# A change to a kernel

A Trainium2 kernel in Tile. Each change is traced through the code before it is run; then its result is given, and at the end why.

## The inputs

From the reference program:

~~~python
D_MODEL = 2048
BATCH = 1
SEQ = 1024
DEPTH = 1
HEAD_DIM = 128
N_Q_HEADS = 8
N_KV_HEADS = 2
GQA_GROUP = N_Q_HEADS // N_KV_HEADS
ATTN_WIDTH = N_Q_HEADS * HEAD_DIM
KV_WIDTH = N_KV_HEADS * HEAD_DIM
WINDOW = 128
BLOCK = 128
SPAN = BLOCK + 2 * WINDOW
N_BUCKETS = 32
MAX_DISTANCE = 128
POOL_SIZES = (2, 4, 8, 16)
N_POOL_GROUPS = len(POOL_SIZES)
POOL_WIDTH = D_MODEL // 2
POOL_GROUP_WIDTH = POOL_WIDTH // N_POOL_GROUPS
SPLIT_WIDTHS = (ATTN_WIDTH, KV_WIDTH, KV_WIDTH, ATTN_WIDTH, POOL_WIDTH, POOL_WIDTH)
SPLIT_POINTS = tuple(int(s) for s in np.cumsum(SPLIT_WIDTHS)[:-1])
IN_WIDTH = int(sum(SPLIT_WIDTHS))
N_BRANCHES = 2
EPS = 1e-6
NEG_INF = -1e30
kernel_name = "hybrid_swa_pool_gated_encoder"
_drawn_inputs = setup_inputs
def setup_inputs(seed: int = 0) -> dict:
    key = jax.random.key(seed)
    ks = jax.random.split(key, 18)
    D = D_MODEL
    nrm = lambda k, shape, s: jax.random.normal(k, shape, jnp.float32) * s
    return {
        "x": nrm(ks[0], (BATCH, SEQ, D), 1.0),
        "c": nrm(ks[1], (BATCH, D), 1.0),
        "rel_bias_table": nrm(ks[2], (N_BUCKETS, N_Q_HEADS), 0.5),
        "w_ada": nrm(ks[3], (DEPTH, D, 3 * D), 0.1 * D ** -0.5),
        "b_ada": nrm(ks[4], (DEPTH, 3 * D), 0.02),
        "pre_norm_g": 1.0 + nrm(ks[5], (DEPTH, D), 0.05),
        "post_norm_g": 1.0 + nrm(ks[6], (DEPTH, D), 0.05),
        "w_in": nrm(ks[7], (DEPTH, D, IN_WIDTH), D ** -0.5),
        "attn_sink": nrm(ks[8], (DEPTH, N_Q_HEADS), 0.5),
        "w_pool_group": nrm(ks[9], (DEPTH, N_POOL_GROUPS, POOL_GROUP_WIDTH, POOL_GROUP_WIDTH),
                            POOL_GROUP_WIDTH ** -0.5),
        "pool_scale": 1.0 + nrm(ks[10], (DEPTH, POOL_WIDTH), 0.1),
        "w_branch_attn": nrm(ks[11], (DEPTH, ATTN_WIDTH, D), ATTN_WIDTH ** -0.5),
        "w_branch_pool": nrm(ks[12], (DEPTH, POOL_WIDTH, D), POOL_WIDTH ** -0.5),
        "w_merge": nrm(ks[13], (DEPTH, D, N_BRANCHES * D), D ** -0.5),
        "b_merge": nrm(ks[14], (DEPTH, N_BRANCHES * D), 0.02),
        "w_out": nrm(ks[15], (DEPTH, D, D), D ** -0.5),
    }
def setup_inputs(seed=0):
    import zlib
    import numpy as np
    out = dict(_drawn_inputs(seed))
    spreads = {}
    factors = {'rel_bias_table': 8.0,
     'b_ada': 2.788,
     'pre_norm_g': 8.0,
     'post_norm_g': 8.0,
     'attn_sink': 8.0,
     'pool_scale': 8.0,
     'w_branch_attn': 5.722,
     'b_merge': 37.48}
    for name, (base, spread) in spreads.items():
        noise = np.random.default_rng([zlib.crc32(name.encode()), seed]).standard_normal(out[name].shape)
        drawn = base * np.exp(spread * noise) if base else spread * noise
        out[name] = __import__('jax').numpy.asarray(drawn.astype(out[name].dtype))
    for name, factor in factors.items():
        out[name] = (out[name] * factor).astype(out[name].dtype)
    return out
~~~

## The kernel

This version passes the check below. Parts that the changes do not touch are left out, as marked.

~~~python
import math
from collections import deque
from contextlib import ExitStack
import numpy as np
import concourse.bass as bass
import concourse.tile as tile
from concourse import mybir
from concourse.masks import make_identity
from concourse._compat import with_exitstack
F32 = mybir.dt.float32
F32R = mybir.dt.float32r
AF = mybir.ActivationFunctionType
ALU = mybir.AluOpType
AX = mybir.AxisListType
PSUM = bass.MemoryType.PSUM
DRAM = bass.MemoryType.DRAM
P = 128
S = 1024
D = 2048
KT = D // P
NH = 8
NKV = 2
GQA = NH // NKV
SPAN = 384
LINE = 512
NB = S // P
EPS = 1e-6
NEG = -1e30
POOLS = (2, 4, 8, 16)
COL_Q, COL_K, COL_V, COL_GA, COL_U, COL_GP = 0, 1024, 1280, 1536, 2560, 3584
HALF = KT // 2
SEEDED = ("z0", "z1")
MOVING = ("B11", "T3", "T2", "B21", "T4", "T1", "B22")
@with_exitstack
def encoder_layer(ctx: ExitStack, tc: tile.TileContext, x, c, table, w_ada, b_ada, pre_g,
# ... lines 36 to 42 left out
    def pool(name, bufs=1, **kw):
        return tc.tile_pool(name=name, bufs=bufs, reuse_waits="tile", **kw)
    const = ctx.enter_context(pool("const"))
    big = ctx.enter_context(pool("big", 56))
    wp = ctx.enter_context(pool("wpool"))
    dram = ctx.enter_context(tc.tile_pool(name="dram", bufs=1, space=DRAM))
    psum = ctx.enter_context(tc.tile_pool(name="psum", bufs=4, space=PSUM))
    cnt, pairs_ = [0], [0]
    def uid(s):
        cnt[0] += 1
        return f"{s}_{cnt[0]}"
    def bank(tag, name="b"):
        return psum.tile([P, 512], F32, tag=tag, name=uid(name), bufs=1 if tag in SEEDED else 2)
    def slot(name, dt=F32R, shape=(P, 512)):
        return big.tile(list(shape), dt, tag="big", name=uid(name))
    def f32(ap):
        return ap.bitcast(F32)
    def keep(ins):
        tc.keep_in_program_order(ins)
    def split(hi, lo, src, pin=False):
        ins = (nc.scalar.activation(hi, src, AF.Copy),
               nc.vector.tensor_tensor(lo, src, f32(hi), ALU.subtract))
        if pin:
            keep(ins[0])
            keep(ins[1])
    def add(o, a, b, eng=None):
        return (eng or nc.vector).tensor_tensor(o, a, b, ALU.add)
    def sub(o, a, b):
        return nc.vector.tensor_tensor(o, a, b, ALU.subtract)
    load = nc.sync.dma_start
    store = nc.sync.dma_start
    ident = const.tile([P, P], F32, name="ident")
    make_identity(nc, ident)
    ones = const.tile([P, 1], F32, name="ones")
    nc.vector.memset(ones, 1.0)
    eps_t = const.tile([P, 1], F32, name="eps_t")
    nc.vector.memset(eps_t, EPS)
    sink_t = const.tile([P, NH], F32, name="sink_t")
    cols = const.tile([P, 104], F32, name="cols")
    sc = const.tile([P, KT], F32, name="sc")
    modc = const.tile([P, 2, 2, HALF], F32, name="modc")
    rstd = const.tile([P, NB], F32, name="rstd")
    NIN = 4608
    JP = KT // 4
    RAMP = 4
    bias_d = dram.tile([NH, P * LINE], F32, name="bias_d")
    line_d = dram.tile([NH, LINE], F32, name="line_d")
    part_d = dram.tile([NIN + 2 * D, S], F32, name="part_d")
    ramp_d = [dram.tile([256, S], F32, name=f"ramp_d{i}") for i in range(RAMP)]
    proj_d = dram.tile([NIN + 2 * D, S], F32, name="proj_d")
    ya_d = dram.tile([NH * P, S], F32, name="ya_d")
    yp_d = dram.tile([NH * P, S], F32, name="yp_d")
    mp_d = dram.tile([D, S], F32, name="mp_d")
    o_d = dram.tile([S // 2, D], F32, name="o_d")
    ws_d = {n: dram.tile([D // 2, D // 2], F32, name=f"ws_d{n}") for n in ("S1", "S2", "S3", "S4")}
    m_d = dram.tile([D, S], F32, name="m_d")
    pg_d = dram.tile([1, D], F32, name="pg_d")
    def put(op, name, j, src):
        hi, lo = op[name][j] or (slot(f"{name}h"), slot(f"{name}l"))
        split(hi, lo, src)
        op[name][j] = (hi, lo)
    def new_op(n=4):
        return {m: [None] * n for m in MOVING}
    def pre_op(j, h1, h2, tmp):
        sub(h1[j][1], h1[j][1], h1[j][0])
        t2 = tmp()
        sub(t2, h2[j][1], h1[j][1])
        return t2
    def fill_op(op, js, h1, h2, t2, now=3):
        def b11(j):
            put(op, "B11", j, h1[j][0])
            sub(h1[j][0], t2[j], h1[j][0])
        def b21(j):
            put(op, "B21", j, h2[j][0])
            sub(h2[j][0], h2[j][0], t2[j])
        groups = [b11] + [lambda j, n=n, s=s: put(op, n, j, s(j)) for n, s in
                          (("T3", lambda j: h1[j][0]), ("T2", lambda j: t2[j]))] + [b21] + \
            [lambda j, n=n, s=s: put(op, n, j, s(j)) for n, s in
             (("T4", lambda j: h2[j][0]), ("T1", lambda j: h1[j][1]), ("B22", lambda j: h2[j][1]))]
        def fill():
            for j in js:
                groups[0](j)
            groups.pop(0)
        for _ in range(now):
            fill()
        fills.extend([fill] * len(groups))
    def load_raws(w, n0, rows, js):
        raws = []
        nj = len(js)
        joint = wp.tile([P, 2, nj, 256], F32, tag="raw", name=uid("raw"), bufs=4) if nj < 4 else None
        for kh in range(2):
            r = joint[:, kh] if nj < 4 else wp.tile([P, nj, 256], F32, tag="raw", name=uid("raw"), bufs=4)
            load(r, rows(w, js, kh)[:, :, n0:n0 + 256])
            raws.append(r)
        return raws
    def rows_apart(w, js, kh):
        r0 = (kh * len(js) + js[0]) * P
        return w[r0:r0 + len(js) * P].rearrange("(k p) n -> p k n", p=P)
    def rows_in_turn(part):
        def rows(w, js, kh):
            r0 = (part * 8 + 2 * js[0]) * P
            return w[r0:r0 + 2 * len(js) * P].rearrange("(k h p) n -> h p k n", h=2, p=P)[kh]
        return rows
    def load_parts(ev, part):
        parts = {}
        for blk in ("22", "21", "11", "12"):
            parts[blk] = ev.tile([P, 512], F32, tag="ev", name=uid("part"))
            load(parts[blk], part(blk))
        return parts
    def strassen(w, n0, rows, js, op, ev, finish, part=None, raws=None, ahead=False):
        nj = len(js)
        raws = raws or load_raws(w, n0, rows, js)
        a11, a21, a12, a22 = (raws[kh][:, :, nt * P:(nt + 1) * P] for kh in range(2) for nt in range(2))
        parts = load_parts(ev, part) if callable(part) else part
        def prep(src):
            hi = wp.tile([P, nj, P], F32R, tag="whi", name=uid("whi"), bufs=4)
            lo = wp.tile([P, nj, P], F32R, tag="wlo", name=uid("wlo"), bufs=4)
            split(hi, lo, src)
            return hi, lo
        def product(wts, mov, ps, fresh=False):
            hi, lo = wts
            for n, (w_, m_) in enumerate(((hi, 0), (hi, 1), (lo, 0))):
                for i, j in enumerate(js):
                    nc.tensor.matmul(ps, w_[:, i], op[mov][j][m_], start=fresh and i == 0 and n == 0,
                                     stop=i == nj - 1 and n == 2, skip_group_check=True)
        def new(name):
            return ev.tile([P, 512], F32, tag="ev", name=uid(name))
        def read(name, blk, ps):
            t = new(name)
            if part is None or name == "u2":
                nc.scalar.activation(t, ps, AF.Copy)
                ps = t
            if part is not None:
                add(t, ps, parts[blk])
            return t
        def result(blk, ps):
            if part is None:
                finish(blk, ps, None, new("c"))
            else:
                finish(blk, ps, parts[blk], parts[blk])
        def first_weights():
            yield prep(a11)
            s3 = wp.tile([P, nj, P], F32, tag="ws", name=uid("ws"))
            sub(s3, a11, a21)
            yield prep(s3)
            add(a21, a21, a22)
            sub(a11, a21, a11)
            yield prep(a11)
        wts = first_weights()
        if ahead:
            wts = iter(list(wts))
            yield
        pairs_[0] += 1
        bx, bz, bv = bank("mm", "X"), bank(SEEDED[pairs_[0] % 2], "Z"), bank("mm", "V")
        product(next(wts), "B11", bx, True)
        nc.scalar.activation(bz, bx, AF.Copy)
        yield
        product(next(wts), "T3", bv, True)
        p7 = read("p7", "22", bv)
        yield
        product(next(wts), "T2", bz)
        u2 = read("u2", "21", bz)
        yield
        product(prep(a12), "B21", bx)
        result("11", bx)
        sub(a12, a12, a11)
        yield
        product(prep(a22), "T4", bv)
        finish("21", bv, u2, u2)
        yield
        product(prep(a21), "T1", bz)
        u4 = new("u4")
        nc.scalar.activation(u4, bz, AF.Copy)
        add(p7, p7, u4)
        finish("22", None, None, p7)
        yield
        product(prep(a12), "B22", bz)
        result("12", bz)
        yield
    def block(d, n0):
        def at(blk):
            r0 = n0 + (P if blk[0] == "2" else 0)
            s0 = 512 if blk[1] == "2" else 0
            return d[r0:r0 + P, s0:s0 + 512]
        return at
    def to_dram(dst):
        def finish(blk, ps, addend, res):
            if ps is not None and addend is None:
                nc.scalar.activation(res, ps, AF.Copy)
            elif ps is not None:
                add(res, ps, addend)
            store(dst(blk), res)
        return finish
    late, fills = [], deque()
    def flush():
        if late:
            next(late.pop())
    def run(gen, side=None, every=(0, 2, 4, 6), at=()):
        for i in range(7):
            if i == 2:
                flush()
            else:
                next(gen)
                if fills:
                    fills.popleft()()
            for n, step in at:
                if n == i:
                    step()
            if side and i in every:
                side.popleft()()
        late.append(gen)
    def weight_of(n0):
        return (w_in, n0) if n0 < NIN else (w_merge, n0 - NIN)
    mid = ExitStack()
    xa = mid.enter_context(pool("xa", 5))
    xa2 = mid.enter_context(pool("xa2"))
    ramp = ExitStack()
    rp = ramp.enter_context(pool("ramp"))
    ev_ctx = ExitStack()
    ev = ev_ctx.enter_context(pool("ev1", 9, side="right"))
    early = ExitStack()
    ep = early.enter_context(pool("early", side="right"))
    rows = ev.tile([P, 512], F32, tag="ev", name="rows")[0:104, 0:P]
    for r0, src in ((0, c[0]), (16, b_ada[0, 0:D]), (32, b_ada[0, D:2 * D]),
                    (48, pre_g[0]), (64, b_merge[0]), (96, pool_scale[0])):
        n = src.shape[0] // P
        nc.scalar.dma_start(rows[r0:r0 + n, :], src.rearrange("(r p) -> r p", p=P))
    nc.scalar.dma_start(sink_t, sink[0:1, :].to_broadcast([P, NH]))
    nsink_t = const.tile([P, NH], F32, name="nsink_t")
    scz = xa2.tile([P, KT, 32], F32, name="scz")
    nc.vector.memset(scz, 0.0)
    pr = bank("at")
    nc.tensor.transpose(pr[:, 0:104], rows, ident[0:104, 0:104])
    nc.scalar.activation(sc, pr[:, 0:16], AF.Silu)
    nc.scalar.activation(scz[:, :, 0], pr[:, 0:16], AF.Silu)
    nc.scalar.activation(cols, pr[:, 0:104], AF.Copy)
    PART = [range(8), range(8, 16)]
    xT = {}
    for s in range(2):
        for k in PART[0]:
            if k % 4 == 3:
                xT[k, s] = rp.tile([P, 512], F32, name=f"xT{k}_{s}")
            else:
                xT[k, s] = slot("xT", F32)
                nc.gpsimd.memset(xT[k, s][:, 0:1], 0.0)
    xts, turn = {}, {}
    def fetch_rows_of_x(s):
        for si in range(4 * s, 4 * s + 4):
            for q in range(4):
                xts[si, q] = slot("xt", F32)
                load(xts[si, q], x[si * P:(si + 1) * P, q * 512:(q + 1) * 512])
    def norm_rows(si):
        ssq = ep.tile([P, 8], F32, tag="ssq", name=f"ssq{si}", bufs=4)
        for q in range(4):
            xt = xts[si, q]
            if q < 2:
                junk = bank("sc", "junk")
                nc.scalar.activation(junk, xt, AF.Square, accum_out=ssq[:, q:q + 1])
            else:
                junk = bank("at", "junk")
                nc.vector.scalar_tensor_tensor(junk, xt, 1.0, xt, op0=ALU.mult, op1=ALU.mult,
                                               accum_out=ssq[:, q:q + 1])
# ... lines 305 to 307 left out
        turn[si] = ep.tile([P, P], F32, tag="turn", name=f"turn{si}", bufs=8)
        nc.vector.tensor_scalar(turn[si], ident, rstd[:, si:si + 1], None, op0=ALU.mult)
    def turn_rows(s):
        for q in range(2):
            banks = [bank(t, "XT1") for t in ("mm", "mm", *SEEDED)]
            for m in range(4):
                for j in range(4):
                    nc.tensor.matmul(banks[j][:, m * P:(m + 1) * P], xts[4 * s + m, q][:, j * P:(j + 1) * P],
                                     turn[4 * s + m], start=True, stop=True)
            for j in range(4):
                if j % 2 == 0:
                    nc.vector.tensor_copy(xT[q * 4 + j, s], banks[j])
                else:
                    nc.scalar.activation(xT[q * 4 + j, s], banks[j], AF.Copy)
    def ada_tile(j, q):
        at = xa.tile([P, 2, 4, P], F32, tag="xa", name=uid("ada"))
        for kk in range(2):
            r0 = (2 * q + kk) * P
            load(at[:, kk].rearrange("p (g h) n -> p g (h n)", g=2), w_ada[r0:r0 + P, 0:2 * D].rearrange("p (g n) -> p g n", g=2)
                 [:, :, j * 256:(j + 1) * 256])
        return at
    def sum_columns(acc):
        pm = bank("at", "PM")
        for g in range(4):
            nc.tensor.matmul(pm[:, g:g + 1], acc[:, g, :], ones, start=True, stop=True)
        return pm
    def mod_columns(j, pm):
        tc.keep_in_program_order(nc.vector.tensor_tensor(
            modc[:, :, :, j], pm[:, 0:4].rearrange("p (g h) -> p g h", g=2),
            cols[:, 16:48].rearrange("p (g k) -> p g k", g=2)[:, :, 2 * j:2 * j + 2], ALU.add))
        nc.vector.scalar_tensor_tensor(modc[:, 1, :, j], modc[:, 1, :, j], 1.0,
                                       cols[:, 48 + 2 * j:50 + 2 * j], op0=ALU.add, op1=ALU.mult)
    def ada_slots(j):
        tiles = []
        for kc in range(KT):
            tiles.append(slot("ada", F32, (P, 4, P)))
            load(tiles[kc].rearrange("p (g h) n -> p g (h n)", g=2),
                 w_ada[kc * P:(kc + 1) * P, 0:2 * D].rearrange("p (g n) -> p g n", g=2)
                 [:, :, j * 256:(j + 1) * 256])
        return tiles
    def modulation(j, tile_of, pin=False):
        st_ = {}
        def step(q):
            if q == 0:
                st_["pv"] = bank("at", "GEMV")
            pv = st_["pv"]
            for kc in range(4 * q, 4 * q + 4):
                g = kc % 4 * 32
                ins = nc.tensor.matmul(pv[g:g + 32, :], scz[:, kc, :], tile_of(kc), start=kc < 4,
                                       stop=kc >= 12, tile_position=(0, g))
                if pin:
                    tc.keep_in_program_order(ins)
            if q == 3:
                acc = xa2.tile([P, 4, P], F32, tag="acc", name=uid("acc"), bufs=2)
                tc.keep_in_program_order(
                    nc.scalar.activation(acc, pv.rearrange("p (g n) -> p g n", g=4), AF.Copy))
                mod_columns(j, sum_columns(acc))
        return [lambda q=q: step(q) for q in range(4)]
    def weigh(acc, t, kc):
        if kc == 0:
            ins = nc.vector.tensor_scalar(acc, t, sc[:, 0:1], None, op0=ALU.mult)
        else:
            ins = nc.vector.scalar_tensor_tensor(acc, t, sc[:, kc:kc + 1], acc,
                                                 op0=ALU.mult, op1=ALU.add)
        tc.keep_in_program_order(ins)
    def ada_sums(j):
        st_ = {}
        def load_(q):
            st_[q] = xa.tile([P, 2, 4, P], F32, tag="xa", name=uid("ada"))
            for kk in range(2):
                r0 = (2 * q + kk) * P
                keep(load(st_[q][:, kk].rearrange("p (g h) n -> p g (h n)", g=2),
                          w_ada[r0:r0 + P, 0:2 * D].rearrange("p (g n) -> p g n", g=2)
                          [:, :, j * 256:(j + 1) * 256]))
        def sum_(q):
            if q == 0:
                st_["acc"] = xa2.tile([P, 4, P], F32, tag="acc", name=uid("acc"), bufs=2)
            at = st_.pop(q)
            for kk in range(2):
                weigh(st_["acc"], at[:, kk], 2 * q + kk)
            if q == 7:
                st_["pm"] = sum_columns(st_["acc"])
        return [(lambda q=q: load_(q), lambda q=q: sum_(q)) for q in range(8)], lambda: mod_columns(j, st_["pm"])
    def modulate(eng, t, k):
        j, kh = k // 2, k % 2
        if eng is nc.scalar:
            eng.activation(t, t, AF.Identity, scale=modc[:, 1, kh, j:j + 1], bias=modc[:, 0, kh, j:j + 1])
        else:
            eng.tensor_scalar(t, t, modc[:, 1, kh, j:j + 1], modc[:, 0, kh, j:j + 1],
                              op0=ALU.mult, op1=ALU.add)
    op = new_op()
    PAIRS = (NIN + 2 * D) // 256
    ORDER = ([COL_K, COL_V] + [b + i * 256 for i in range(4) for b in (COL_Q, COL_GA)]
             + [b + i * 256 for i in range(4) for b in (COL_U, COL_GP)]
             + [NIN + i * 256 for i in range(16)])
    def claim(j):
        for name in MOVING:
            op[name][j] = slot(f"{name}h"), slot(f"{name}l")
            for t in op[name][j]:
                nc.gpsimd.memset(f32(t)[:, 0:1], 0.0)
    def fill(j):
        (b11, b12), (b21, b22) = ((xT[k, 0], xT[k, 1]) for k in (2 * j, 2 * j + 1))
        modulate(nc.scalar, b11, 2 * j)
        modulate(nc.vector, b12, 2 * j)
        modulate(nc.vector, b22, 2 * j + 1)
        modulate(nc.scalar, b21, 2 * j + 1)
        put(op, "B11", j, b11)
        sub(b12, b12, b11)
        t2 = rp.tile([P, 512], F32, tag="tf", name=uid("tf"), bufs=2)
        sub(t2, b22, b12)
        sub(b11, t2, b11)
        put(op, "B21", j, b21)
        put(op, "T2", j, t2)
        sub(b21, b21, t2)
        for name, src in (("T3", b11), ("T4", b21), ("T1", b12), ("B22", b22)):
            put(op, name, j, src)
    def ramp_gen(jj, i, parts, **kw):
        w, n0 = weight_of(ORDER[i])
        dst = block(part_d, ORDER[i]) if jj else block(ramp_d[i], 0)
        return strassen(w, n0, rows_in_turn(0), (2 * jj, 2 * jj + 1), op, ev, to_dram(dst), parts, raws[i], **kw)
    fetch_rows_of_x(0)
    fetch_rows_of_x(1)
    raws = [load_raws(*weight_of(ORDER[0]), rows_in_turn(0), [0, 1])]
    ada = [ada_slots(0), ada_slots(1)]
    claim(0)
    ada.append(ada_slots(2))
    claim(1)
    raws += [load_raws(*weight_of(ORDER[i]), rows_in_turn(0), [0, 1]) for i in range(1, RAMP)]
    ada3 = [ada_tile(3, q) for q in range(5)]
    def tile3(kc):
        if kc // 2 == len(ada3):
            ada3.append(ada_tile(3, kc // 2))
        return ada3[kc // 2][:, kc % 2]
    side = deque(modulation(2, ada[2].__getitem__, True))
    for n, step in zip((6, 9, 12, 15), modulation(3, tile3, True)):
        side.extend([lambda: None] * (n - len(side)) + [step])
    for s in range(2):
        for si in range(4 * s, 4 * s + 4):
            norm_rows(si)
        turn_rows(s)
    early.close()
    nc.vector.tensor_scalar(nsink_t, sink_t, -1.0, None, op0=ALU.mult)
    for step in modulation(0, ada[0].__getitem__):
        step()
    fill(0)
    gen = ramp_gen(0, 0, None, ahead=True)
    next(gen)
    for step in modulation(1, ada[1].__getitem__):
        step()
    fill(1)
    for tag in SEEDED:
        hi = op["B11"][0][0]
        nc.tensor.matmul(bank(tag, "OPEN"), hi[:, 0:P], hi, start=True, stop=True)
    for _ in range(2):
        side.popleft()()
    parts = {}
    for i in range(RAMP):
        run(ramp_gen(0, i, None) if i else gen, side, range(7),
            ((4, lambda: parts.update({0: load_parts(ev, block(ramp_d[0], 0))})),) if i == RAMP - 1 else ())
    raws = [load_raws(*weight_of(ORDER[i]), rows_in_turn(0), (2, 3)) for i in range(RAMP)]
    fill(2)
    fill(3)
    ramp.close()
    pev = ramp.enter_context(pool("rampev", 6))
    for i in range(RAMP):
        run(ramp_gen(1, i, parts[i]), side, range(7),
            ((3, lambda i=i: parts.update({i + 1: load_parts(pev, block(ramp_d[i + 1], 0))})),)
            if i < RAMP - 1 else ())
    flush()
    ramp.close()
    ev_ctx.close()
    ev_ctx = ExitStack()
    ev = ev_ctx.enter_context(pool("ev1a", 6, side="right"))
    wsp = ev_ctx.enter_context(pool("wsum1", 6, side="right"))
    i = RAMP
    ready = []
    def fetch_pair(n):
        ready.append(load_raws(*weight_of(ORDER[n]), rows_in_turn(0), range(4)))
    def pass1(n, side, every, steps={}):
        nonlocal i
        for k in range(n):
            if not ready:
                fetch_pair(i)
            at = [(at, step) for at in range(7) for step in steps.get(7 * k + at, ())]
            if i + 1 < PAIRS:
                at.append((2, lambda i=i: fetch_pair(i + 1)))
            w, n0 = weight_of(ORDER[i])
            run(strassen(w, n0, rows_in_turn(0), range(4), op, ev, to_dram(block(part_d, ORDER[i])),
                         raws=ready.pop(0)), side, every[k % len(every)], at)
            i += 1
        flush()
    def wo_rows(kh):
        return w_out.rearrange("(j h p) n -> h p j n", h=2, p=P)[kh]
    def ws_rows(name):
        return ws_d[name].rearrange("(j p) n -> p j n", p=P)
    def weight_sums(j, i):
        a, done = {}, []
        def fetch():
            for name, kh, nh in (("11", 0, 0), ("21", 0, 1), ("22", 1, 1), ("12", 1, 0)):
                a[name] = wsp.tile([P, 512], F32, tag="sw", name=uid("sw"))
                n0 = nh * (D // 2) + i * 512
                load(a[name], wo_rows(kh)[:, j, n0:n0 + 512])
        def make():
            s2 = wsp.tile([P, 512], F32, tag="sw", name=uid("sw"))
            keep(sub(a["21"], a["11"], a["21"]))
            keep(sub(s2, a["22"], a["21"]))
            keep(add(a["11"], a["11"], s2))
            keep(sub(a["12"], a["12"], s2))
            done.extend((("S3", a["21"]), ("S2", s2), ("S1", a["11"]), ("S4", a["12"])))
        def put_by():
            for name, t in done:
                store(ws_rows(name)[:, j, i * 512:(i + 1) * 512], t)
        return fetch, make, put_by
    gate_ctx = ExitStack()
    gp = gate_ctx.enter_context(pool("gatep"))
    gacc = gp.tile([P, D], F32, name="gacc")
    def gate_sum(kc, q):
        st_ = {}
        def load_():
            st_["at"] = xa.tile([P, 1024], F32, tag="xa", name=uid("gada"))
            keep(load(st_["at"], w_ada[kc * P:(kc + 1) * P, 2 * D + q * 1024:2 * D + (q + 1) * 1024]))
        return load_, lambda: weigh(gacc[:, q * 1024:(q + 1) * 1024], st_["at"], kc)
    tab = gp.tile([33, NH], F32, name="tab")
    def bias_lines():
        nc.gpsimd.memset(tab, 1.0)
        load(tab[0:32, :], table)
        oh = ev.tile([P, 512], F32, tag="ev", name="oh")[0:33, :]
        nc.gpsimd.dma_start(oh, onehot)
        pb = bank("sc")
        nc.tensor.matmul(pb[0:NH, :], tab, oh, start=True, stop=True)
        bl = ev.tile([P, 512], F32, tag="ev", name="bl")[0:NH, :]
        nc.scalar.activation(bl, pb[0:NH, :], AF.Copy)
        nc.gpsimd.dma_start(line_d, bl)
        nc.gpsimd.dma_start(bias_d.rearrange("h (p l) -> h p l", l=LINE),
              bass.AP(line_d.tensor, line_d.offset, [[LINE, NH], [0, P], [1, LINE]]))
    gsum = {}
    def gate_columns(n):
        if n == 0:
            rows = gp.tile([KT * 2, P], F32, name="grows")
            for r0, src in ((0, b_ada[0, 2 * D:3 * D]), (KT, post_g[0])):
                load(rows[r0:r0 + KT, :], src.rearrange("(r p) -> r p", p=P))
            pt = bank("at")
            nc.tensor.transpose(pt[:, 0:2 * KT], rows, ident[0:2 * KT, 0:2 * KT])
            gsum["cols"] = gp.tile([P, 2 * KT], F32, name="gcols")
            nc.scalar.activation(gsum["cols"], pt[:, 0:2 * KT], AF.Copy)
        elif n < 5:
            if n == 1:
                gsum["bank"] = bank("at", "GATE")
            for k in range(4 * n - 4, 4 * n):
                nc.tensor.matmul(gsum["bank"][:, k:k + 1], gacc[:, k * P:(k + 1) * P], ones,
                                 start=True, stop=True)
        else:
            t, gcols = gp.tile([P, KT], F32, name="gate"), gsum["cols"]
            add(t, gsum["bank"][:, 0:KT], gcols[:, 0:KT])
            nc.vector.tensor_tensor(t, t, gcols[:, KT:2 * KT], ALU.mult)
            pt = bank("at")
            nc.tensor.transpose(pt[0:KT, 0:P], t, ident)
            rows = gp.tile([KT, P], F32, name="grow")
            nc.scalar.activation(rows, pt[0:KT, 0:P], AF.Copy)
            store(pg_d.rearrange("o (k p) -> (o k) p", p=P), rows)
    AHEAD = 3
# ... lines 569 to 574 left out
    def unit_step(n):
        m = n - AHEAD
        if m in then:
            then[m]()
        if m >= 0:
            units[m][1]()
        if n < len(units):
            units[n][0]()
    side = deque(lambda n=n: unit_step(n) for n in range(len(units) + AHEAD))
    side.append(bias_lines)
    side.extend(lambda n=n: gate_columns(n) for n in range(6))
    EASY = ((0, 2, 4, 6), (1, 3, 5))
    n1 = -(-2 * len(side) // 7)
    sums = deque(weight_sums(j, h_) for h_ in range(2) for j in range(KT // 2))
    def lay_out(n, first, last):
        steps = {}
        for k in range(n):
            for at, step in zip((0, 5, 7), sums.popleft()):
                steps.setdefault(first + (last - first) * k // n + at, []).append(step)
        assert max(steps) < last + 2
        return steps
    pass1(n1, side, EASY, lay_out(11, 70, 7 * n1 - 2))
    assert not side
    gate_ctx.close()
    mid.close()
    ev_ctx.close()
    ev_ctx = ExitStack()
    ev = ev_ctx.enter_context(pool("ev1b", 6, side="right"))
    xin = ev_ctx.enter_context(pool("xin", 3, side="right"))
    mid = ExitStack()
    wsp = mid.enter_context(pool("wsum2", 5))
    sp = mid.enter_context(pool("src"))
    h = {k: [sp.tile([P, 512], F32, name=f"h{k}_{s}") for s in range(2)] for k in PART[1]}
    def fetch_x(si, q):
        xt = xin.tile([P, 512], F32, tag="xt2", name=uid("xt"))
        c0 = 1024 + q * 512
        load(xt, x[si * P:(si + 1) * P, c0:c0 + 512])
        nc.scalar.activation(xt, xt, AF.Copy, scale=rstd[:, si:si + 1])
        return xt
    def turn_x(si, q, xt):
        pt = bank("sc")
        for j in range(4):
            nc.tensor.transpose(pt[:, j * P:(j + 1) * P], xt[:, j * P:(j + 1) * P], ident)
        for j in range(4):
            dst = h[8 + q * 4 + j][si // 4][:, (si % 4) * P:(si % 4 + 1) * P]
            nc.scalar.activation(dst, pt[:, j * P:(j + 1) * P], AF.Copy)
    held = {}
    def x_step(n):
        if n < 2 * NB:
            held[n] = fetch_x(n // 2, n % 2)
        if n >= 2:
            turn_x((n - 2) // 2, n % 2, held.pop(n - 2))
    side = deque(lambda n=n: x_step(n) for n in range(2 * NB + 2))
    side.extend(lambda k=k, s=s: modulate((nc.scalar, nc.vector)[s], h[k][s], k) for k in PART[1] for s in range(2))
    h1, h2, t2 = {j: h[8 + 2 * j] for j in range(4)}, {j: h[9 + 2 * j] for j in range(4)}, {}
    def pre(j):
        t2[j] = pre_op(j, h1, h2, lambda: wsp.tile([P, 512], F32, tag="sw", name=uid("tf")))
    side.extend(lambda j=j: pre(j) for j in range(4))
    pass1(PAIRS - i, side, ((0, 1, 2, 4, 5, 6),), lay_out(5, 0, 35))
    assert not side and not sums
    op = new_op()
    fill_op(op, range(4), h1, h2, t2)
    ev_ctx.close()
    ev_ctx = ExitStack()
    ev = ev_ctx.enter_context(pool("ev2", 7, side="right"))
    pidx = [0]
    side = deque()
    def next_pair(every=(0, 1, 3, 4, 6)):
        n = ORDER[pidx[0]]
        w, n0 = weight_of(n)
        run(strassen(w, n0, rows_in_turn(1), range(4), op, ev, to_dram(block(proj_d, n)),
                     block(part_d, n)), side, every)
        pidx[0] += 1
    for _ in range(4):
        next_pair()
    mid.close()
    with pool("attn") as ap:
        kv = {}
        def take_kv(kvh, what):
            hi = ap.tile([P, S], F32R, tag=what + "hi", name=uid(what))
            lo = ap.tile([P, S], F32R, tag=what + "lo", name=uid(what))
            col = (COL_K if what == "k" else COL_V) + kvh * P
            for s in range(2):
                sl = slice(s * 512, (s + 1) * 512)
                raw = ap.tile([P, 512], F32, tag="raw", name=uid("kvr"), bufs=2)
# ... lines 660 to 668 left out
        LAG_T, LAG_V = 1, 2
        UNITS = [(hp, j) for hp in range(NH // 2) for j in range(NB)]
        def fetch_q(u):
            hp, j = UNITS[u]
            for e in range(2):
                h = 2 * hp + e
                if j == 0:
                    bt[e] = ap.tile([P, SPAN], F32, tag=f"bt{e}", name=f"bt{h}")
                    load(bt[e], bass.AP(bias_d.tensor, bias_d[h].offset + 127, [[LINE - 1, P], [1, SPAN]]))
                qraw[e] = ap.tile([P, 512], F32, tag="raw", name=uid("qr"), bufs=2)
                load(qraw[e], proj_d[COL_Q + h * P:COL_Q + (h + 1) * P, j * P:j * P + 512])
        def split_q(e):
            hi = ap.tile([P, 512], F32R, tag=f"qhi{e}", name=uid("qhi"))
            lo = ap.tile([P, 512], F32R, tag=f"qlo{e}", name=uid("qlo"))
            nc.scalar.activation(hi, qraw[e], AF.Copy, scale=P ** -0.5)
            nc.vector.scalar_tensor_tensor(lo, qraw[e], P ** -0.5, f32(hi), op0=ALU.mult, op1=ALU.subtract)
            q[e] = hi, lo
        def open_gate(u):
            hp, j = UNITS[u]
            for e in range(2):
                h = 2 * hp + e
                g[e] = ap.tile([P, 512], F32, tag=f"g{e}", name=uid("g"))
                load(g[e], proj_d[COL_GA + h * P:COL_GA + (h + 1) * P, j * P:j * P + 512])
                nc.scalar.activation(g[e], g[e], AF.Silu)
        def blk(j):
            b0, b1 = max(0, j - 1), min(NB, j + 2)
            return b0, b1 - b0
        def scores(u, e):
# ... lines 697 to 705 left out
            p = ap.tile([P, SPAN], F32, tag="p", name=uid("p"), bufs=3)[:, 0:n * P]
            m = ap.tile([P, 4], F32, tag="m", name=uid("m"), bufs=4)
# ... lines 708 to 717 left out
        def turn(u, e):
            _, n = blk(UNITS[u][1])
            if e == 0:
                pv[u] = [ap.tile([P, 3, 2, P], F32R, tag=f"pp{i}", name=uid("pp")) for i in range(2)]
            p = pr.pop((u, e))
            pt = bank("at", "PT")
            for i in range(n):
                nc.tensor.transpose(pt[:, i * P:(i + 1) * P], p[:, i * P:(i + 1) * P], ident)
            split(pv[u][0][:, 0:n, e], pv[u][1][:, 0:n, e], pt[:, 0:n * P].rearrange("p (b q) -> p b q", b=n))
        def values(u):
# ... lines 728 to 737 left out
            for e in range(2):
                nc.vector.tensor_tensor(g[e][:, qs], po[:, e * P:(e + 1) * P], g[e][:, qs], ALU.mult)
                if j % 4 == 3:
                    h = 2 * hp + e
                    store(ya_d[h * P:(h + 1) * P, (j - 3) * P:(j + 1) * P], g[e])
        def step(u, e):
            nu = len(UNITS)
            if e == 0 and 0 <= u - LAG_V < nu:
                values(u - LAG_V)
            if 0 <= u - LAG_T < nu:
                turn(u - LAG_T, e)
            if u < nu:
                if u % 16 == 0 and e == 0:
                    take_kv(UNITS[u][0] * 2 // GQA, "k")
                if u % 4 == 0:
                    split_q(e)
                scores(u, e)
            if e == 1:
                if u % 4 == 3 and u + 1 < nu:
                    fetch_q(u + 1)
                c_ = u - LAG_V + 1
                if 0 <= c_ < nu:
                    if c_ % 16 == 0:
                        take_kv(UNITS[c_][0] * 2 // GQA, "v")
                    if c_ % 4 == 0:
                        open_gate(c_)
# ... lines 764 to 769 left out
    PAD = 8
    with pool("pool") as pp:
        pooled, sil = {}, {}
        def window(g, w, j):
            i = 2 * g + j
            u = pp.tile([P, S + 2 * PAD], F32, tag="u", name=f"u{i}")
# ... lines 776 to 780 left out
            while n < w:
                nxt = pp.tile([P, S + 2 * PAD], F32, tag="win", name=f"win{i}_{n}", bufs=2)
# ... lines 783 to 793 left out
            hi = pp.tile([P, S], F32R, tag="phi", name=f"phi{i}", bufs=2)
            lo = pp.tile([P, S], F32R, tag="plo", name=f"plo{i}", bufs=2)
# ... lines 796 to 798 left out
        def mix(g, j):
            i = 2 * g + j
            if j == 0:
                raw = pp.tile([P, 2, 256], F32, tag="wg", name=f"wg{g}")
                load(raw, w_pg[g].rearrange("(k p) n -> p k n", p=P))
                gh = pp.tile([P, 2, 256], F32R, tag="wgh", name=f"wgh{g}")
                gl = pp.tile([P, 2, 256], F32R, tag="wgl", name=f"wgl{g}")
# ... lines 806 to 825 left out
        def fetch_gate_of(i):
            sils.append(pp.tile([P, S], F32, tag="sil", name=f"sil{i}"))
            load(sils[0], proj_d[COL_GP + i * P:COL_GP + (i + 1) * P, :])
# ... lines 829 to 838 left out
    def y_steps(yd, store_to):
        def get(k, s):
            t = sp.tile([P, 512], F32, tag="y", name=uid("y"), bufs=16)
            load(t, yd[k * P:(k + 1) * P, s * 512:(s + 1) * 512])
            h1, h2, _ = store_to
            (h1 if k < 4 else h2).setdefault(k % 4, []).append(t)
        def pre(j):
            h1, h2, t2 = store_to
            t2[j] = pre_op(j, h1, h2, lambda: sp.tile([P, 512], F32, tag="tf", name=uid("tf"), bufs=4))
        return [lambda k=k, s=s: get(k, s) for k in (0, 4, 1, 5, 2, 6, 3, 7) for s in range(2)] + \
            [lambda j=j: pre(j) for j in range(4)]
# ... lines 850 to 858 left out
    ev = ev_ctx.enter_context(pool("ev3", 6, side="right"))
    ssq = const.tile([P, NB, 4], F32, name="ssq_o")
    def put_op(n, jp, op, m, t2):
        name = MOVING[n]
        b11, b12, b21, b22 = (m[kh][jp][:, :, c * 256:(c + 1) * 256] for kh in range(2) for c in range(2))
        src = {"B11": b11, "T3": b11, "T2": t2[jp], "B21": b21, "T4": b21, "T1": b12, "B22": b22}[name]
        hi, lo = slot("mh", F32R, (P, 2, 256)), slot("ml", F32R, (P, 2, 256))
        split(hi, lo, src, True)
        op[name][jp] = hi, lo
        if name == "B11":
            keep(sub(b11, t2[jp], b11))
        elif name == "B21":
            keep(sub(b21, b21, t2[jp]))
    ops = [new_op(JP), new_op(JP)]
    for b, w in enumerate((w_ba, w_bp)):
# ... lines 874 to 877 left out
        else:
# ... lines 879 to 883 left out
            def merged_tiles():
                return [[mr.tile([P, 2, 512], F32, tag="m", name=uid("m"), bufs=2 * JP) for _ in range(JP)]
                        for _ in range(2)]
            def merged_sums(m, t2, jp):
                b12 = m[0][jp][:, :, 256:512]
                keep(sub(b12, b12, m[0][jp][:, :, 0:256]))
                t2[jp] = mr.tile([P, 2, 256], F32, tag="t2", name=uid("t2"), bufs=JP)
                keep(sub(t2[jp], m[1][jp][:, :, 256:512], b12))
# ... lines 892 to 896 left out
        def fetch_gate(i, blk, b=b):
            gt = ev.tile([P, 512], F32, tag="gt", name=uid("gt"), bufs=4)
            load(gt, block(proj_d, NIN + b * D + i * 256)(blk))
            gates[i, blk] = gt
            shut.append((gt, 64 + b * KT + 2 * i + (1 if blk[0] == "2" else 0)))
        def open_gate():
            gt, col = shut.popleft()
            nc.scalar.activation(gt, gt, AF.Sigmoid, bias=cols[:, col:col + 1])
        wanted = deque((i, blk) for i in range(8) for blk in ("11", "21", "22", "12"))
        for _ in range(4):
            fetch_gate(*wanted.popleft())
        for i in range(8):
            def finish(blk, ps, addend, res, gates=gates, shut=shut, open_gate=open_gate, i=i, b=b):
# ... lines 910 to 918 left out
                else:
                    if blk[1] == "1":
                        dst = mt[int(blk[0]) - 1][i // 2][:, i % 2]
                    else:
                        dst = ev.tile([P, 512], F32, tag="pv", name=uid("pv"), bufs=2)
# ... lines 924 to 938 left out
        assert not side
    def fetch_merged(m, kh, jp):
        for n in range(2):
            k = 2 * (2 * jp + n) + kh
            load(m[kh][jp][:, n], m_d[k * P:(k + 1) * P, 512:1024])
    def weights(name, i, jp):
        raw = wp.tile([P, 2, 512], F32, tag="raw", name=uid("wr"), bufs=4)
        if name in ws_d:
            load(raw, ws_rows(name)[:, 2 * jp:2 * jp + 2, i * 512:(i + 1) * 512])
        else:
            n0 = (name[1] == "2") * (D // 2) + i * 512
            load(raw, wo_rows(int(name[2]) - 1)[:, 2 * jp:2 * jp + 2, n0:n0 + 512])
        return raw
    def out_mm(pb, op, name, j, t, w, first, last):
        ts_ = slice(t * P, (t + 1) * P)
        hi, lo = (o_[:, j % 2, ts_] for o_ in op[name][j // 2])
        nc.tensor.matmul(pb, hi, w[0], start=first, stop=False, skip_group_check=True)
        nc.tensor.matmul(pb, lo, w[0], start=False, stop=False, skip_group_check=True)
        nc.tensor.matmul(pb, hi, w[1], start=False, stop=last, skip_group_check=True)
    xrow, held = {}, {}
    def rows_of(T, n):
        return out[T * P:(T + 1) * P, n * 512:(n + 1) * 512]
    def square(src, T, n):
        nc.scalar.activation(bank("at", "junk"), src, AF.Square, accum_out=ssq[:, T, n:n + 1])
    def row_scale(T):
        s_ = const.tile([P, 3], F32, tag="st", name=uid("st"), bufs=4)
        nc.vector.tensor_reduce(s_[:, 0:1], ssq[:, T], op=ALU.add, axis=AX.X)
        nc.scalar.activation(s_[:, 1:2], s_[:, 0:1], AF.Sqrt, bias=eps_t, scale=1.0 / D)
        nc.vector.reciprocal(s_[:, 2:3], s_[:, 1:2])
        return s_[:, 2:3]
    def finish_block(T, n, scale):
        r = held.pop((T, n))
        keep(nc.vector.scalar_tensor_tensor(r, r, scale, xrow.pop((T, n)), op0=ALU.mult, op1=ALU.add))
        store(rows_of(T, n), r)
    def fetch_x_block(T, n, tile_of):
        xrow[T, n] = tile_of("xr")
        load(xrow[T, n], x[T * P:(T + 1) * P, n * 512:(n + 1) * 512])
    def row_tiles():
        m = mr.tile([P, 2, 512], F32, tag="m", name=uid("mo"), bufs=2 * JP)
        return m[:, 0], m[:, 1]
    first_raws = []
    def out_pair(half, i, op, between, after=None):
# ... lines 981 to 984 left out
        def fetch_gain():
            for nh in range(2):
                g[nh] = ev.tile([P, 512], F32, tag="ev", name=uid("pg"))
                n0 = nh * (D // 2) + i * 512
                load(g[nh], pg_d[0:1, n0:n0 + 512].to_broadcast([P, 512]))
        def split_weights(wname, ring=True, pin=()):
            for jp in range(JP):
                raw = first_raws.pop(0) if wname == "A11" and first_raws else weights(wname, i, jp)
                for jj in range(2):
                    hi, lo = (wp.tile([P, 512], F32R, tag=t, name=uid(t), bufs=4) if ring else slot(t)
                              for t in ("whi", "wlo"))
                    split(hi, lo, raw[:, jj], 2 * jp + jj in pin)
                    yield hi, lo
        def product(wname, mov, pbs, fresh=False):
            ws = split_weights(wname)
            n, nj = next(count), 2 * JP
# ... lines 1001 to 1013 left out
        def tiles(name):
            tag, bufs = {"p7": ("gt", 4), "u2": ("gt", 4), "c11": ("ev", 4), "u4": ("pv", 2)}[name]
            return [ev.tile([P, 512], F32, tag=tag, name=uid(name), bufs=bufs) for _ in range(2)]
        def copies(ts, pbs):
            for t in range(2):
                nc.scalar.activation(ts[t], pbs[t], AF.Copy)
            return ts
        def result(blk, t, src, dst):
            T, nh = half * 4 + (int(blk[1]) - 1) * 2 + t, int(blk[0]) - 1
            n = 2 * nh + i
            square(src, T, n)
            nc.vector.tensor_tensor(dst, src, g[nh], ALU.mult)
            if stays:
                held[T, n] = dst
            else:
                store(o_d[T * P:(T + 1) * P, n * 512:(n + 1) * 512], dst)
        def kept(tag):
            return list(row_tiles()) if half == 1 and i == 0 else tiles(tag)
# ... lines 1032 to 1076 left out
    side = deque()
    ring = deque()
    def first_rows(T, n):
        def place(name):
            ring.rotate(-1)
            return ring[-1]
        def fetch():
            if (T, n) not in held:
                held[T, n] = place("fo")
                load(held[T, n], o_d[T * P:(T + 1) * P, n * 512:(n + 1) * 512])
            fetch_x_block(T, n, place)
        def put_out():
            if T not in scales:
                scales[T] = row_scale(T)
            finish_block(T, n, scales[T])
        return fetch, put_out
    def steps(n):
        for _ in range(n):
            if side:
                side.popleft()()
    later = deque((kh, jp) for kh in range(2) for jp in range(JP))
    def fetch_next():
        if later:
            fetch_merged(nextm, *later.popleft())
    def between_00(n, jp):
        if n < 6:
            put_op(n + 1, jp, ops[0], mt, mt2)
        if n == 4 and jp == JP - 1:
            nextm.extend(merged_tiles())
        if n >= 5 and jp:
            fetch_next()
    def between_01(n, jp):
        if n == 0 and jp:
            fetch_next()
        if n == 1:
            merged_sums(nextm, nextt2, jp)
        for k in ((), (), (0,), (1, 2), (3,), (4,), (5,))[n]:
            put_op(k, jp, ops[1], nextm, nextt2)
# ... lines 1115 to 1129 left out
    def between_11(n, jp):
        if jp % 2 and n < 3:
            steps(1)
        if jp == JP - 1 and n in (2, 4):
            for T in (4, 5) if n == 2 else (6, 7):
                for b in range(4):
                    fetch_x_block(T, b, lambda name: slot(name, F32))
    def third_block():
        assert not side
        for T in (4, 5):
            scale = row_scale(T)
            for b in range(4):
                finish_block(T, b, scale)
# ... lines 1143 to 1146 left out
_INS = ['x', 'c', 'rel_bias_table', 'w_ada', 'b_ada', 'pre_norm_g', 'post_norm_g', 'w_in',
        'attn_sink', 'w_pool_group', 'pool_scale', 'w_branch_attn', 'w_branch_pool', 'w_merge',
        'b_merge', 'w_out']
def _bucket_rows():
    rel = np.arange(LINE) - 255
    n = np.abs(rel)
    nf = np.maximum(n, 1).astype(np.float32)
    large = 8 + (np.log(nf / np.float32(8)) / np.float32(math.log(16.0)) * np.float32(8)).astype(np.int32)
    large = np.minimum(large, 15)
    bucket = np.where(rel > 0, 16, 0) + np.where(n < 8, n, large)
    rows = np.zeros((33, LINE), np.float32)
    ok = n <= 128
    rows[bucket[ok], np.arange(LINE)[ok]] = 1.0
    rows[32, ~ok] = NEG
    return rows
def kernel(**inputs):
# ... lines 1163 to 1167 left out
    for name, a in given:
        arrays[f"in_{name}_dram"] = a
        args.append(nc.dram_tensor(f"in_{name}_dram", a.shape, mybir.dt.from_np(a.dtype),
                                   kind="ExternalInput").ap())
    args.append(nc.dram_tensor("out_0_dram", (1, S, D), F32, kind="ExternalOutput").ap())
# ... lines 1173 to 1177 left out
~~~

## The check

Each version is built for the chip and then run in the instruction-level simulator with its race detector on. The run must end, and the outputs must be finite and agree with the reference within bounds. A version can fail by a data race, a semaphore race, a deadlock, NaN or inf, wrong values, a read of memory that it has not written, or a refusal by the build. The simulator fills memory that was never written with NaN and refuses most reads of bytes that still belong to an earlier tile. Tile gives a tile its slot at its first write; tiles of one tag take their slots in the order in which the code first writes them, while other ready work may be reordered; a deadlock over slots is found when the kernel is built.

## Change 1, to the kernel above

~~~diff
--- before.py
+++ after.py
@@ -1,5 +1,6 @@
 import math
 from collections import deque
+from functools import partial
 from contextlib import ExitStack
 import numpy as np
 import concourse.bass as bass
@@ -84,7 +85,7 @@
     rstd = const.tile([P, NB], F32, name="rstd")
     NIN = 4608
     JP = KT // 4
-    RAMP = 4
+    RAMP = 5
     bias_d = dram.tile([NH, P * LINE], F32, name="bias_d")
     line_d = dram.tile([NH, LINE], F32, name="line_d")
     part_d = dram.tile([NIN + 2 * D, S], F32, name="part_d")
@@ -347,7 +348,7 @@
         return tiles
     def modulation(j, tile_of, pin=False):
         st_ = {}
-        def step(q):
+        def step(q, between=None):
             if q == 0:
                 st_["pv"] = bank("at", "GEMV")
             pv = st_["pv"]
@@ -361,8 +362,10 @@
                 acc = xa2.tile([P, 4, P], F32, tag="acc", name=uid("acc"), bufs=2)
                 tc.keep_in_program_order(
                     nc.scalar.activation(acc, pv.rearrange("p (g n) -> p g n", g=4), AF.Copy))
+                if between:
+                    between()
                 mod_columns(j, sum_columns(acc))
-        return [lambda q=q: step(q) for q in range(4)]
+        return [partial(step, q) for q in range(4)]
     def weigh(acc, t, kc):
         if kc == 0:
             ins = nc.vector.tensor_scalar(acc, t, sc[:, 0:1], None, op0=ALU.mult)
@@ -405,22 +408,30 @@
             op[name][j] = slot(f"{name}h"), slot(f"{name}l")
             for t in op[name][j]:
                 nc.gpsimd.memset(f32(t)[:, 0:1], 0.0)
-    def fill(j):
+    def fill(j, plain=None):
         (b11, b12), (b21, b22) = ((xT[k, 0], xT[k, 1]) for k in (2 * j, 2 * j + 1))
         modulate(nc.scalar, b11, 2 * j)
         modulate(nc.vector, b12, 2 * j)
         modulate(nc.vector, b22, 2 * j + 1)
         modulate(nc.scalar, b21, 2 * j + 1)
         put(op, "B11", j, b11)
+        if plain is not None:
+            put(op, "B21", j, b21)
+            plain.append((slot("B12h"), slot("B12l")))
+            split(*plain[-1], b12)
+            put(op, "B22", j, b22)
         sub(b12, b12, b11)
         t2 = rp.tile([P, 512], F32, tag="tf", name=uid("tf"), bufs=2)
         sub(t2, b22, b12)
         sub(b11, t2, b11)
-        put(op, "B21", j, b21)
+        if plain is None:
+            put(op, "B21", j, b21)
         put(op, "T2", j, t2)
         sub(b21, b21, t2)
-        for name, src in (("T3", b11), ("T4", b21), ("T1", b12), ("B22", b22)):
+        for name, src in (("T3", b11), ("T4", b21), ("T1", b12)):
             put(op, name, j, src)
+        if plain is None:
+            put(op, "B22", j, b22)
     def ramp_gen(jj, i, parts, **kw):
         w, n0 = weight_of(ORDER[i])
         dst = block(part_d, ORDER[i]) if jj else block(ramp_d[i], 0)
@@ -432,14 +443,20 @@
     claim(0)
     ada.append(ada_slots(2))
     claim(1)
-    raws += [load_raws(*weight_of(ORDER[i]), rows_in_turn(0), [0, 1]) for i in range(1, RAMP)]
+    def fetch_raws(i):
+        raws.append(load_raws(*weight_of(ORDER[i]), rows_in_turn(0), [0, 1]))
+    fetch_raws(1)
+    fetch_raws(2)
     ada3 = [ada_tile(3, q) for q in range(5)]
+    for i in range(3, RAMP):
+        fetch_raws(i)
     def tile3(kc):
         if kc // 2 == len(ada3):
             ada3.append(ada_tile(3, kc // 2))
         return ada3[kc // 2][:, kc % 2]
-    side = deque(modulation(2, ada[2].__getitem__, True))
-    for n, step in zip((6, 9, 12, 15), modulation(3, tile3, True)):
+    group2 = deque(modulation(2, ada[2].__getitem__, True))
+    side = deque()
+    for n, step in zip((1, 4, 7, 10), modulation(3, tile3, True)):
         side.extend([lambda: None] * (n - len(side)) + [step])
     for s in range(2):
         for si in range(4 * s, 4 * s + 4):
@@ -447,22 +464,49 @@
         turn_rows(s)
     early.close()
     nc.vector.tensor_scalar(nsink_t, sink_t, -1.0, None, op0=ALU.mult)
-    for step in modulation(0, ada[0].__getitem__):
+    weights0 = []
+    for j in range(2):
+        hi, lo = (wp.tile([P, 2, 256], F32R, tag=t, name=uid(t), bufs=4) for t in ("whi", "wlo"))
+        for kh in range(2):
+            split(hi[:, kh], lo[:, kh], raws[0][kh][:, j])
+        weights0.append((hi, lo))
+    opened, right_top = {}, []
+    def plain_block(blk, j):
+        nt, s = int(blk[0]) - 1, int(blk[1]) - 1
+        if j == 0:
+            opened[blk] = bank("mm" if s == 0 else "sc", "PB")
+        whi, wlo = (w[:, :, nt * P:(nt + 1) * P] for w in weights0[j])
+        mov = (op["B11"][j], op["B21"][j]) if s == 0 else (right_top[j], op["B22"][j])
+        for kh in range(2):
+            for n, (w, m) in enumerate(((whi, 0), (whi, 1), (wlo, 0))):
+                keep(nc.tensor.matmul(opened[blk], w[:, kh], mov[kh][m], start=j == kh == n == 0,
+                                      stop=j == kh == 1 and n == 2, skip_group_check=True))
+        if j:
+            to_dram(block(ramp_d[0], 0))(blk, opened[blk], None, ev.tile([P, 512], F32, tag="ev", name=uid("c")))
+    for step in modulation(0, ada[0].__getitem__, True):
         step()
-    fill(0)
-    gen = ramp_gen(0, 0, None, ahead=True)
-    next(gen)
-    for step in modulation(1, ada[1].__getitem__):
-        step()
-    fill(1)
+    fill(0, right_top)
+    s0, s1, s2, s3 = modulation(1, ada[1].__getitem__, True)
+    s0()
+    s1()
+    plain_block("11", 0)
+    plain_block("21", 0)
+    s2()
+    plain_block("12", 0)
+    s3(lambda: plain_block("22", 0))
+    fill(1, right_top)
+    for _ in range(3):
+        group2.popleft()()
+    plain_block("11", 1)
+    plain_block("21", 1)
+    group2.popleft()(lambda: plain_block("12", 1))
+    plain_block("22", 1)
     for tag in SEEDED:
         hi = op["B11"][0][0]
-        nc.tensor.matmul(bank(tag, "OPEN"), hi[:, 0:P], hi, start=True, stop=True)
-    for _ in range(2):
-        side.popleft()()
+        keep(nc.tensor.matmul(bank(tag, "OPEN"), hi[:, 0:P], hi, start=True, stop=True))
     parts = {}
-    for i in range(RAMP):
-        run(ramp_gen(0, i, None) if i else gen, side, range(7),
+    for i in range(1, RAMP):
+        run(ramp_gen(0, i, None), side, range(7),
             ((4, lambda: parts.update({0: load_parts(ev, block(ramp_d[0], 0))})),) if i == RAMP - 1 else ())
     raws = [load_raws(*weight_of(ORDER[i]), rows_in_turn(0), (2, 3)) for i in range(RAMP)]
     fill(2)
~~~

### Trace

1. The hunks, in order.
- `partial` is imported.
- `RAMP` goes from 4 to 5: one more `ramp_d` tile, five `raw` tiles (4 bufs) per ramp half, and `pass1` starts at `i = 5`.
- `modulation.step` gains `between`, called between the `acc` copy and `sum_columns` (bank tag `at`).
- `fill` gains `plain`: `B21` and `B22` are put early, and two new tiles `B12h`, `B12l` of tag `big` (56 bufs) are written per `j`.
- Raw loads are regrouped around `ada3`. Modulation 2 moves to `group2`, and modulation 3 sits at `side` indices 1, 4, 7, 10.
- `weights0` takes two `whi` and two `wlo` tiles. `plain_block` holds two `mm` and two `sc` banks. Modulations 0 and 1, the plain matmuls and the `OPEN` matmuls are pinned with `keep`.
- The first ramp loop runs `i = 1..4`.

2. Does `plain_block` compute the right sums? `raws[0][kh][:, j]` holds weight rows `k = 2j + kh` under `rows_in_turn(0)`. For `s == 0`, `mov` is `B11[j]` = `xT[2j, 0]` and `B21[j]` = `xT[2j+1, 0]`. For `s == 1`, it is `right_top[j]` = `xT[2j, 1]` and `B22[j]` = `xT[2j+1, 1]`. `split(*plain[-1], b12)` stands before `sub(b12, b12, b11)`, so the unmodified block is taken. `nt` picks the weight columns as `block` picks the rows. `start` is true only at `j = kh = n = 0`, and each block has its own bank. The arithmetic agrees, and the operands are SBUF `F32R` into `F32` PSUM.

3. PSUM banks. `mm` 2, `sc` 2, `at` 2, `z0` and `z1` make 8. Blocks 11 and 21 hold both `mm` banks, and 12 and 22 hold both `sc` banks, until their `j = 1` calls. Between those calls only `at` is requested: `GEMV`, then `PM`, each released by the `acc` copy and `mod_columns`. Earlier `mm` and `sc` tiles belong to `turn_rows` and `norm_rows`, which need nothing later. The banks suffice.

4. Written bits of `z0` and `z1`. The `OPEN` matmul still writes all 512 columns with `start=True` before the first seeded `product(..., "T2", bz)`. It is the first write of its tag after `turn_rows`. The seeded accumulation therefore still adds.

5. Tags `raw`, `whi`, `wlo`. `fetch_raws(4)` is the fifth `raw` tile and needs `raws[0]` released. Its only readers are the four `weights0` splits, which need only the load and free `whi`/`wlo` slots. `weights0` holds 2 of 4 slots of each tag, `[P, 2, 256]` at 2048 bytes, the same as `[P, 4, P]`. No cycle forms here.

6. Tag `big`: first writes in code order, numbered.
- `xT` memsets: 2 × 6 = 12, numbers 1–12 (`k % 4 == 3` lives in `rp`).
- `xt` loads: 32, numbers 13–44.
- `ada_slots(0)`: 45–60. `ada_slots(1)`: 61–76.
- `claim(0)`: 7 × 2 memsets, 77–90.
- `ada_slots(2)`: 91–106.
- `claim(1)`: 107–120.
- New: `B12h`, `B12l` of `fill(0)`: 121, 122. Those of `fill(1)`: 123, 124.

With 56 slots, write number N needs N − 56 releases.

7. Check against the passing version. The 32 `xt` tiles are released by `norm_rows` and `turn_rows` (lines 305–307 are left out; the count assumes the most favourable case). `ada[0]` releases 16 after modulation 0, and `ada[1]` releases 16 after modulation 1. That gives 56 + 32 + 16 + 16 = 120, exactly the end of `claim(1)`. There `fill(0)` allocated no `big` tile, since `put` finds `op[name][j]` claimed. Those three sources leave no spare slot.

8. Can `B12h` (121) and `B12l` (122) get slots? They need 65 and 66 releases. The candidates are as follows.
- `xt`: 32.
- `ada[0]`: 16, after the four pinned steps of modulation 0.
- `ada[1]`: `s0`, `s1` and `s2` read `kc = 0..11`, giving 12. `s3` reads `kc = 12..15`. Its matmuls are pinned (`pin` is `True`) and are written after `plain_block("12", 0)`, whose pinned matmuls read `right_top[0]`, that is tiles 121 and 122.
- `ada[2]`: read only by `group2`, pinned and written after `fill(1)`, so later still on TensorE.
- `xT[0, 1]` (`b12`): read by the split itself.
- `xT[0, 0]`, `xT[1, 0]`, `xT[1, 1]`: `sub(t2, b22, b12)`, `sub(b11, t2, b11)` and `sub(b21, b21, t2)` all follow `sub(b12, b12, b11)`. That line overwrites `b12` and so waits for the split's reads. None is released.
- The other `xT` tiles wait for `fill(1)` to `fill(3)`, which need later `modc` columns.
- `claim(0)` tiles live through all of `pass1`.

The total is 32 + 16 + 12 = 60 releases, so allocation stops at number 116, inside `claim(1)`.

9. Following the cycle. Numbers 117–120 need the last four `ada[1]` tiles, which need `s3`. `s3` is kept behind `plain_block("12", 0)`. That block needs tiles 121 and 122, which are first written after 117–120.

Would moving `s3` alone past the pin be enough? It gives 64 releases, reaching 120, still short of 121. The next release must come from `ada[2]`, whose readers are also pinned behind the plain blocks, or from `xT`, which waits on the split. The cycle stands on every schedule that honours `keep` among TensorE instructions, and it is a cycle over slots.

10. `side` in the ramp. The deque has 11 entries, and `run` pops 7 per pair under `if side`. Modulation 3 ends at index 10, in the second pair, ahead of `fill(2)` and `fill(3)`. Modulation 2 is finished by the four `group2.popleft()` calls. Every `modc` column is written before its read.

11. Second ramp half. Five `load_raws` share four slots. The fifth waits for `ramp_gen(1, 0, parts[0])`, whose parts were loaded at `i == RAMP - 1` from `ramp_d[0]`. All four blocks of `ramp_d[0]` are stored by the `if j:` branch. `parts[1..4]` follow at step 3 of each pair, from `ramp_d[1..4]`, which `ramp_gen(0, i, None)` writes.

12. The last `pass1`. `PAIRS` = 34, and its `side` has 18 + 16 + 4 = 38 entries at 6 per pair, so 7 pairs are needed before `assert not side and not sums`. It now gets 34 − 5 − `n1` pairs, which requires `n1 ≤ 22`. `units` is defined in lines 569–574, which are left out, so this stays open.

13. Weighing. Values, banks, written bits and the `raw`/`whi`/`wlo` rings close (steps 2–5, 10, 11). The three sources of step 7 left the `big` tag no slot to spare at 120 writes. The change adds two writes that `fill(0)` needs before it can release any `xT` tile, while the readers of the remaining `ada` tiles are pinned behind the consumer of those two tiles. This fault follows from printed lines and holds on every schedule that keeps the pins. The assertion of step 12 is only a possibility. The forecast is a deadlock over `big` slots, found when the kernel is built.

Verdict before the run: it deadlocks (chance of passing: 6 in 100).

### Result

The version deadlocked.

~~~text
DeadlockException: Deadlock detected!
Tile T1h_119_372 (needed by I-374, InstMemset from kernel.py::410) is waiting for a slot of tag 'big' of pool 'big' (bufs=56); all of that tag's slots are held by B11h_109_352, B11h_79_292, B11l_110_353, B11l_80_293, B21h_115_364, B21h_85_304, B21l_116_365, B21l_86_305, B22h_91_316, B22l_92_317, T1h_89_312, T1l_90_313, T2h_113_360, T2h_83_300, T2l_114_361, T2l_84_301, T3h_111_356, T3h_81_296, T3l_112_357, T3l_82_297, T4h_117_368, T4h_87_308, T4l_118_369, T4l_88_309, ada_100_334, ada_101_336, ada_102_338, ada_103_340, ada_104_342, ada_105_344, ada_106_346, ada_107_348, ada_108_350, ada_75_284,  [cut]
Tile X_209_829 (needed by I-836, InstMatmult from kernel.py::167) is waiting for a slot of tag 'mm' of pool 'psum' (bufs=2); all of that tag's slots are held by PB_191_691, PB_192_698.
Tile whi_219_864 (needed by I-866, InstActivation from kernel.py::64) is waiting for a slot of tag 'whi' of pool 'wpool' (bufs=4); all of that tag's slots are held by whi_180_617, whi_182_623, whi_212_832, whi_215_845.
Tile ws_263_1055 (needed by I-1056, InstTensorTensor from kernel.py::72) is waiting for a slot of tag 'ws' of pool 'wpool' (bufs=1); all of that tag's slots are held by ws_236_941.
Tile ada_235_936 (needed by I-937, InstDMACopy from kernel.py::327) is waiting for a slot of tag 'xa' of pool 'xa' (bufs=5); all of that tag's slots are held by ada_125_386, ada_126_389, ada_127_392, ada_128_395, ada_129_398.
Tile raw_308_1239 (needed by I-1240, InstDMACopy from kernel.py::136) is waiting for a slot of tag 'raw' of pool 'wpool' (bufs=4); all of that tag's slots are held by raw_123_380, raw_124_383, raw_130_401, raw_131_404.
If the tiles on a line above must be live at the same time, raise bufs= for their tag or give some of them another tag.
  line 1217, in kernel: with tile.TileContext(nc) as tc:
~~~

## Trying a fix

Steps 8 and 9 found this fault. T1h_119 is number 117 there, the first write beyond its 60 releases, and the printed holders include ada_75 and claimed tiles before the list is cut. X_209 waits because PB_191 and PB_192, the open mm banks, cannot finish.

~~~diff
--- before.py
+++ after.py
@@ -418,5 +418,5 @@
         if plain is not None:
             put(op, "B21", j, b21)
-            plain.append((slot("B12h"), slot("B12l")))
+            plain.append(tuple(ev.tile([P, 512], F32R, tag="ev", name=uid(n)) for n in ("B12h", "B12l")))
             split(*plain[-1], b12)
             put(op, "B22", j, b22)
~~~

The `big` tag returns to 120 writes through `claim(1)`: `fill(0)` runs, plain blocks 11, 21 and 12 of j = 0 follow, then `s3` frees the last four `ada[1]` tiles. Tag `ev` has 9 bufs and takes `rows`, four B12 tiles and four outputs before any reuse, so no space is added. The trace reached the context's exit, hence step 12's assertions held. A second hidden wait over `raw` or `whi`, or a race, remains the risk, though none is visible. Chance of passing: 84 in 100.

The patched version passed the check.

The run confirms that the `big` cycle is gone and that no second fault shows in the simulator; the patched version was not run on a chip. The patch cures the fault and keeps the whole change. It gives up some room in `ev`: later tiles of that tag reuse the slots of the four B12 tiles, so they wait for the plain blocks to read them. The forecast's 120 counts `big` writes only through `claim(1)`; `fill(2)` and `fill(3)` write more.

## Why change 1 failed

The rule comes from the check's statement: tiles of one tag are first written in the order in which the code writes them. A new tile therefore queues behind every earlier first write of its tag, and a release cannot count towards it if the releasing reader is kept behind the new tile's consumer.

In the original kernel `fill(0)` allocated no `big` tile, so modulation 1 never waited behind `claim(1)`.

The build yields no program.

On a chip. The build stops while the instructions are being ordered, so no program exists and nothing reaches a chip.

The trace in hindsight. Steps 8 and 9 decided the case and hold. Step 7 rested on left-out lines of `norm_rows` for the release of all 32 `xt` tiles, and the match at write 117 bears that out. Step 12 rested on the left-out `units`. Its doubt about `assert not side and not sums` is settled, because the patched version keeps `RAMP = 5` and the same `pass1` calls and passes. That version also keeps the code of steps 2–5, 10 and 11, so those closures hold in the simulator.

To carry over. When a change adds tiles to a shared slot tag, number that tag's first writes in code order and count the releases each new write needs. Leave out any release whose reader is pinned behind, or depends on, the consumer of the new tile.
